# A change to a kernel

A Trainium2 kernel in raw Bass. Each change is traced through the code before it is run; then its result is given, and at the end why.

## The inputs

From the reference program:

~~~python
D_MODEL = 1024
BATCH = 1
SEQ = 256
DEPTH = 1
PLE_DIM = 256
D_CONF = D_MODEL // 2
D_SC = D_MODEL // 2
N_GROUPS_CONF = 8
N_GROUPS_SC = 8
CONF_KERNEL = 31
SC_KERNEL = 3
FFN_KERNEL = 3
D_FF = 2816
EPS = 1e-6
W_IN_COLS = 2 * D_CONF + 3 * D_SC + 2 * D_MODEL
HEAD_DIM = 64
SWA_Q_HEADS = 8
SWA_KV_HEADS = 2
SWA_GROUP = SWA_Q_HEADS // SWA_KV_HEADS
WINDOW = 128
DIFF_HEADS = 4
DIFF_V_DIM = 2 * HEAD_DIM
SWA_WIDTH = SWA_Q_HEADS * HEAD_DIM
DIFF_WIDTH = DIFF_HEADS * DIFF_V_DIM
MIX_WIDTH = SWA_WIDTH + DIFF_WIDTH
QA_COLS = SWA_Q_HEADS * HEAD_DIM
KA_COLS = SWA_KV_HEADS * HEAD_DIM
VA_COLS = SWA_KV_HEADS * HEAD_DIM
QB_COLS = DIFF_HEADS * 2 * HEAD_DIM
KB_COLS = DIFF_HEADS * 2 * HEAD_DIM
VB_COLS = DIFF_HEADS * DIFF_V_DIM
IN_COLS = QA_COLS + KA_COLS + VA_COLS + QB_COLS + KB_COLS + VB_COLS
Q_BLOCK = 128
D_FF_2 = 4 * D_MODEL
CONV_WIDTH = 3
_drawn_inputs = setup_inputs
def setup_inputs(seed=0):
    out = dict(first_inputs(seed))
    for name, value in second_inputs(seed + 1).items():
        if name != "x":
            out[name + "_2"] = value
    return out
def setup_inputs(seed=0):
    import zlib
    import numpy as np
    out = dict(_drawn_inputs(seed))
    spreads = {}
    factors = {'b_gate': 8.0,
     'ln_a_b': 4.768,
     'conv_f_b': 4.076,
     'g_ple': 5.335,
     'diff_lq1_2': 6.161,
     'diff_lk1_2': 5.218,
     'conv_b_2': 3.421,
     'diff_lq2_2': 64.0,
     'diff_lk2_2': 64.0}
    for name, (base, spread) in spreads.items():
        noise = np.random.default_rng([zlib.crc32(name.encode()), seed]).standard_normal(out[name].shape)
        drawn = base * np.exp(spread * noise) if base else spread * noise
        out[name] = __import__('jax').numpy.asarray(drawn.astype(out[name].dtype))
    for name, factor in factors.items():
        out[name] = (out[name] * factor).astype(out[name].dtype)
    return out
~~~

## The kernel

This version passes the check below. Parts that the changes do not touch are left out, as marked.

~~~python
import math
from contextlib import ExitStack
import numpy as np
import concourse.bass as bass
from concourse import mybir
P = 128
TOK = 256
D = 1024
DC = D // P
D_CONF = D_SC = 512
CK = D_CONF // P
TAPS_A, TAPS_B, TAPS_F = 31, 3, 3
D_FF = 2816
FC = D_FF // P
# ... lines 15 to 17 left out
HD = 64
EPS = 1e-6
SWA_HEADS, DIFF_HEADS = 8, 4
LAMBDA_INIT = 0.8 - 0.6 * math.exp(-0.3 * 0)
# ... lines 22 to 27 left out
UNIT0, BLOCKS, UNITS = {}, {}, {}
_n = 0
for _name, _units, _blocks in PHASES:
    UNIT0[_name], BLOCKS[_name], UNITS[_name] = _n, _blocks, _units
    _n += _units
N_UNITS = _n
RING = 4
LEAD = 3
# ... lines 36 to 78 left out
        IN2_TILE[_tile] = TILE0["in2"] + len(IN2_TILE)
    for _c in _step["y_chunks"]:
        IN2_TILE["y", _c] = TILE0["in2"] + len(IN2_TILE)
CHUNK0 = {}
_n = 0
# ... lines 84 to 90 stand in the diff
for _name in NORMS:
    for _c in range(CK if _name == "ln" else DC):
        for _key in [("final", _c), ("final_g", _c)] if _name == "final" else [(_name, _c)]:
            SQ[_key] = len(SQ) + 1
# ... lines 95 to 112 stand in the diff
            ("attn_pre_g_2", DC), ("swa_out_g_2", 4), ("diff_subln_g_2", 1), ("attn_post_g_2", DC),
            ("ffn_pre_g_2", DC), ("conv_w_2", 2 * FC2 * TAPS_F), ("conv_b_2", 2 * FC2),
            ("ffn_post_g_2", DC)]
COL = {}
_n = 0
for _name, _cols in VEC_COLS:
    COL[_name] = _n
# ... lines 120 to 157 left out
        r[t] = ("src_ready", CHUNK0["y"] + tile[1] + 1) if tile[0] == "y" else \
# ... lines 159 to 161 left out
def build(nc, d):
    f32, f32r = mybir.dt.float32, mybir.dt.float32r
    ALU, ACT, AX = mybir.AluOpType, mybir.ActivationFunctionType, mybir.AxisListType
    ds = bass.ds
    with ExitStack() as ctx:
        sem = lambda name: ctx.enter_context(nc.semaphore(name))
        at = [(nc.sbuf_base + 63) // 32 * 32]
        def sb(name, shape, dt=f32, offset=None):
            size = 4 * math.prod(shape[1:])
            size = (size + 31) // 32 * 32
            if offset is not None:
                return nc.alloc_sbuf_tensor_at(name, shape, dt, offset=offset)
            t = nc.alloc_sbuf_tensor_at(name, shape, dt, offset=at[0])
            at[0] += size
            return t
# ... lines 177 to 180 left out
        X = sb("X", [P, DC, TOK])
        branch = sb("branch", [P, DC, TOK])
        h_hi = sb("h_hi", [P, DC, TOK], f32r)
        h_lo = sb("h_lo", [P, DC, TOK], f32r)
        h2_hi, h2_lo = sb("h2_hi", [P, DC, TOK], f32r), sb("h2_lo", [P, DC, TOK], f32r)
        src = [sb(f"src{i}", [P, TOK]) for i in range(2)]
        tmp = [sb(f"tmp{i}", [P, TOK]) for i in range(4)]
        sq = [sb(f"sq{i}", [P, TOK]) for i in range(4)]
        sumsq = sb("sumsq", [P, 2, TOK])
        scales = sb("scales", [P, 2, TOK])
# ... lines 191 to 196 stand in the diff
        lexp = sb("lexp", [P, 2])
        neg_lam = sb("neg_lam", [P, 1])
        sinks = sb("sinks", [P, SWA_HEADS])
        mean_sq = sb("mean_sq", [P, 4])
        rstd_sq = sb("rstd_sq", [P, 2])
        rstd_in2 = sb("rstd_in2", [P, 2])
        rstd = sb("rstd", [P, 2])
        minus_half = sb("minus_half", [P, 8])
        zero = sb("zero", [P, 1])
        ev = [sb(f"ev{i}", [P, TOK]) for i in range(4)]
# ... lines 207 to 221 left out
        conv = place("conv", [P, CK, TOK])
# ... lines 223 to 225 left out
        a_hi, a_lo = place("a_hi", [P, CK, TOK], f32r), place("a_lo", [P, CK, TOK], f32r)
        mix = place("mix", [P, DC, TOK])
        p_raw = place("p_raw", [P, 2, TOK])
        lqk, lprod = place("lqk", [P, 4, HD]), place("lprod", [P, 2, HD])
        p_hi, p_lo = place("p_hi", [P, 2, TOK], f32r), place("p_lo", [P, 2, TOK], f32r)
# ... lines 231 to 246 left out
        y_ss = place("y_ss", [P, 5, 2])
        y_ms, y_rstd = place("y_ms", [P, 5, 2]), place("y_rstd", [P, 5, 2])
        bank = [ctx.enter_context(nc.psum_tensor(f"bank{i}", [P, 512], f32)) for i in range(8)]
        stat, rbc = bank[4], bank[5]
        a_pad = [bank[6], bank[7], bank[4], bank[5]]
# ... lines 252 to 258 stand in the diff
        unit_done = sem("unit_done")
        src_ready = sem("src_ready")
        op_hi, op_lo = sem("op_hi"), sem("op_lo")
        p_hi_ready, p_lo_ready = sem("p_hi_ready"), sem("p_lo_ready")
        sq_src = sem("sq_src")
# ... lines 264 to 270 left out
        h_hi_ready = sem("h_hi_ready")
        h_lo_ready = sem("h_lo_ready")
        scaled = sem("scaled")
        gg_ready = sem("gg_ready")
        rstd_ready = sem("rstd_ready")
        rbc_ready = sem("rbc_ready")
        memset_done = sem("memset_done")
        pool_const = sem("pool_const")
        lam_step, lam_exp = sem("lam_step"), sem("lam_exp")
        sig_ready = sem("sig_ready")
# ... lines 281 to 286 left out
        ln_step = sem("ln_step")
        silu_ready = sem("silu_ready")
# ... lines 289 to 310 left out
        out_dve, out_pool = sem("out_dve"), sem("out_pool")
        stored = sem("stored")
        def slot(u):
            return u % RING
# ... lines 315 to 322 stand in the diff
                    sp.wait_ge(lo_ready[s], n)
# ... lines 324 to 332 stand in the diff
                         .rearrange("p (c t) -> p c t", c=4)).then_inc(const_in, 16)
            sp.dma_start(sinks[:], d["sinks"].partition_broadcast(P)).then_inc(const_in, 16)
            for name, units, _ in PHASES:
                base = UNIT0[name]
                first = RING if name == "in" else 0
                full = (units - first) // RING
# ... lines 339 to 344 left out
            for c in range(DC):
                sp.wait_ge(out_dve if c % 2 else out_pool, c // 2 + 1)
                sp.dma_start(d["out"].rearrange("p (c t) -> p c t", c=DC)[:, c, :], X[:, c, :]
                             ).then_inc(stored, 16)
            sp.wait_ge(stored, 16 * DC)
        @block.gpsimd
        def _(pool):
            nc.gpsimd.memset(minus_half[:], -0.5).then_inc(pool_const, 1)
            pool.wait_ge(pool_const, 1)
            def rest_of_unit(u, it=0, blocks=None):
                if u < N_UNITS and on_pool(u):
                    s, n = slot(u), (blocks or unit_blocks(u)) * P
                    pool.wait_ge(hi_ready, RING * it + (u + 1))
                    nc.gpsimd.tensor_tensor(w_lo[s][:, 0:n], raw[s][:, 0:n],
                                            w_hi[s][:, 0:n].bitcast(f32), ALU.subtract
                                            ).then_inc(lo_ready[s], 1)
# ... lines 361 to 373 left out
                return pow_step, 1
            def after_small():
                pool.wait_ge(pow_step, steps[0])
            def power(name):
                pool.wait_ge(ms_ready, NORM[name] + 1)
                nc.gpsimd.tensor_tensor(rstd[:], mean_sq[:, 0:2], minus_half[:, 0:2], ALU.pow
                                        ).then_inc(rstd_ready, 1)
# ... lines 381 to 389 stand in the diff
            for j in range(RING):
                rest_of_unit(UNIT0["up"] + j + LEAD)
                if j == 0:
                    power("up")
            with pool.Fori(1, FC // 2, 1) as it:
                for j in range(RING):
# ... lines 396 to 415 left out
            pool.wait_ge(ms_ready, NORM["final"] + 1)
# ... lines 417 to 434 left out
            for n, step in enumerate(STEPS):
# ... lines 436 to 442 left out
                if 3 <= n < 3 + DC:
                    c = n - 3
                    if c == 0:
                        pool.wait_ge(h_lo_ready, DEFERRED0["in2"] + DC)
                        pool.wait_ge(scales_ready, SCALES["final"])
                        pool.wait_ge(vec_in, 16)
                    nc.gpsimd.tensor_scalar(X[:, c, :], X[:, c, :], vcol("g_final", c), None,
                                            ALU.mult).then_inc(x_final, 1)
# ... lines 451 to 485 left out
        def _(act):
            def round_unit(u, it=0, blocks=None):
                s, n = slot(u), (blocks or unit_blocks(u)) * P
                act.wait_ge(raw_in[s], 16 * it + 16 * (u // RING + 1))
                if u >= RING:
                    act.wait_ge(unit_done, RING * it + (u - RING + 1))
                nc.scalar.activation(w_hi[s][:, 0:n], raw[s][:, 0:n], ACT.Copy).then_inc(hi_ready, 1)
            def ahead(u):
                if u + LEAD < N_UNITS:
                    round_unit(u + LEAD)
            def square(name, c, source, scale=1.0):
                if c == 0:
                    if NORM.get(name, 0) > 0:
                        act.wait_ge(stat_ready, NORM[name])
                    to = sumsq[:, 1 if name == "final_g" else 0, :]
                else:
                    n = ADD[name, c]
                    if n > 4:
# ... lines 504 to 514 stand in the diff
                nc.scalar.activation(scales[:, 0:parts, :].rearrange("p s t -> p (s t)"),
                                     rbc[:, 0:parts * TOK], ACT.Copy).then_inc(scales_ready, 1)
# ... lines 517 to 538 stand in the diff
                                     ).then_inc(p_hi_ready, 1)
            for i in range(CK):
                for r in range(3):
                    u = 8 + 3 * i + r
                    ahead(u)
                    if r == 0:
                        act.wait_ge(unit_done, u + 1)
                        act.wait_ge(pad_ready, i + 1)
                        nc.scalar.activation(ev[i][:], bank[slot(u)][:, 0:TOK], ACT.Copy
# ... lines 548 to 553 stand in the diff
                if n == 1:
                    round_chunk(CHUNK0["s"] + CK - 1, s_hi[:, CK - 1, :])
                act.wait_ge(unit_done, u + 1)
                g, c, b = (gate_b, n, DC + n) if n < DC else (gate_a, n - DC, n - DC)
                nc.scalar.activation(g[:, c, :], bank[slot(u)][:, 0:TOK], ACT.Sigmoid,
# ... lines 559 to 580 stand in the diff
                    round_chunk(CHUNK0["mix"] + c, h2_hi[:, c, :])
            for c in range(DC):
                ahead(UNIT0["o"] + c)
                gained_and_squared("up", "up", c, vcol("g_ffn", c))
            def round_hidden(n0, j, q):
                act.wait_ge(src_ready, j + (n0 + 1))
                nc.scalar.activation(f_hi[:, ds(j, 1), :], src[q][:], ACT.Copy).then_inc(op_hi, 1)
            def gelu(name, j, q, per_pair):
                act.wait_ge(taps_done, 2 * per_pair * j + (TAPS_DONE0[name] + 2))
                nc.scalar.activation(ev[q][:], cg[q][:], ACT.Gelu_apprx_tanh).then_inc(gelu_ready, 1)
            def feed_forward(name, it, value_conv, w, b, first=False, last_blocks=None):
                base, t0, n0 = UNIT0[name], TILE0[name], FF_CHUNK0[name]
                per_pair = 2 if value_conv else 1
                for n in range(RING):
# ... lines 595 to 601 left out
                    if r == 0 or value_conv:
                        act.wait_ge(scaled, RING * it + (SCALED0[name] + n + 1))
                        col = per_pair * j + r
                        nc.scalar.activation((cg if r == 0 else cv)[q][:],
                                             bank[slot(t0 + n)][:, 0:TOK], ACT.Identity,
                                             bias=vcol(b, col), scale=vcol(w, 3 * col + 2)
# ... lines 608 to 610 left out
            up = ("conv_f_w", "conv_f_b")
# ... lines 612 to 628 left out
            act.wait_ge(gg_ready, 1)
            for c in range(DC):
# ... lines 631 to 634 left out
                act.wait_ge(scaled, SCALED0["gate"] + c + 1)
                if c >= 4:
                    act.wait_ge(res_step, c - 4 + 1)
                nc.scalar.activation(ev[c % 4][:], bank[slot(TILE0["gate"] + c)][:, 0:TOK],
                                     ACT.Sigmoid).then_inc(pg_ready, 1)
# ... lines 640 to 642 left out
            def copy_v(tile, unit):
# ... lines 644 to 652 left out
                else:
                    nc.scalar.activation(v_b[:, i, :], source[:], ACT.Copy,
                                         scale=rstd_in2[:, i:i + 1]).then_inc(v_ready, 1)
            def exps(m):
# ... lines 657 to 660 left out
                for b, (lo, hi) in enumerate(((0, P), (P, 3 * P))):
                    nc.scalar.activation(prob[m % 2][:, lo:hi], score[m % 2][:, lo:hi], ACT.Exp,
                                         bias=neg_max[:, m, b:b + 1],
                                         accum_out=row_sum[:, m, b:b + 1]).then_inc(exp_done, 1)
                if kind == "swa":
                    nc.scalar.activation(sink_exp[:, m, :], neg_max[:, m, :], ACT.Exp,
                                         bias=sinks[:, h:h + 1]).then_inc(sink_done, 1)
# ... lines 668 to 696 left out
            def keep_branch(name, norm, c, unit, gain):
                act.wait_ge(unit_done, unit + 1)
                source = bank[slot(TILE0[name] + c)][:, 0:TOK]
                square(norm, c, source)
                nc.scalar.activation(branch[:, c, :], source, ACT.Identity, bias=zero[:, 0:1],
                                     scale=vcol(gain, c)).then_inc(branch_ready, 1)
# ... lines 703 to 708 left out
            up2 = ("conv_w_2", "conv_b_2")
# ... lines 710 to 721 left out
        def _(dve):
            def rest_of_unit(u, it=0, blocks=None):
                if on_pool(u):
                    return
                s, n = slot(u), (blocks or unit_blocks(u)) * P
                dve.wait_ge(hi_ready, RING * it + (u + 1))
                nc.vector.tensor_tensor(w_lo[s][:, 0:n], raw[s][:, 0:n],
                                        w_hi[s][:, 0:n].bitcast(f32), ALU.subtract
                                        ).then_inc(lo_ready[s], 1)
            def ahead(u):
# ... lines 732 to 738 stand in the diff
                                               ).then_inc(h_lo_ready, 1)
            def mean_square(name):
                dve.wait_ge(stat_ready, NORM[name] + 1)
                if name == "final":
                    nc.vector.tensor_copy(mean_sq[:, 2:4], stat[:, 2:4])
                nc.vector.tensor_scalar(mean_sq[:, 0:2], stat[:, 0:2], EPS, None, ALU.add
                                        ).then_inc(ms_ready, 1)
            def scale_tile(name, n, t, u, it=0):
                dve.wait_ge(unit_done, RING * it + (u + 1))
                if isinstance(it, int) and n == 0:
                    dve.wait_ge(scales_ready, SCALES[name])
                tile = bank[slot(t)][:, 0:TOK]
                nc.vector.tensor_tensor(tile, tile, scales[:, 0, :], ALU.mult).then_inc(scaled, 1)
            def src_free(n):
                if n >= 2:
                    dve.wait_ge(op_lo, n - 1)
            def rest_of_chunk(n, hi, lo):
# ... lines 756 to 796 stand in the diff
                    tap = TAPS_A - 1 if k == 0 else k - 1
                    for r in range(2):
                        i = 2 * pair + r
                        w = vcol("conv_a_w", i * TAPS_A + tap)
# ... lines 801 to 805 left out
                        else:
                            dve.wait_ge(conv_step, 2 * n + r - 1)
                            nc.vector.scalar_tensor_tensor(conv[:, i, :], a_pad[i][:, tap:tap + TOK],
                                                           w, conv[:, i, :], ALU.mult, ALU.add
                                                           ).then_inc(conv_step, 1)
# ... lines 811 to 818 stand in the diff
                    if i >= 2:
                        dve.wait_ge(memset_done, 8)
# ... lines 821 to 827 stand in the diff
                                        ALU.subtract).then_inc(p_lo_ready, 1)
            for i in range(CK):
                for r in range(3):
                    u = 8 + 3 * i + r
                    ahead(u)
                    if r == 0 and i > 0:
                        rest_of_chunk(CHUNK0["s"] + i - 1, s_hi[:, i - 1, :], s_lo[:, i - 1, :])
                    if r == 1:
                        dve.wait_ge(sig_ready, CK + i + 1)
                        dve.wait_ge(unit_done, u + 1)
                        nc.vector.tensor_tensor(cv_pad[:, i, TAPS_B - 1:], bank[slot(u)][:, 0:TOK],
                                                ev[i][:], ALU.mult).then_inc(pad_ready, 1)
                    conv_beside(u)
                    if r == 2:
                        n, sc = CHUNK0["s"] + i, sconv[:, i % 2, :]
                        dve.wait_ge(pad_ready, CK + i + 1)
# ... lines 844 to 846 left out
                        for tap in (0, 1):
                            dve.wait_ge(sconv_step, 3 * i + 1 + tap)
                            nc.vector.scalar_tensor_tensor(sc, cv_pad[:, i, tap:tap + TOK],
                                                           vcol("conv_b_w", 3 * i + tap), sc,
                                                           ALU.mult, ALU.add).then_inc(sconv_step, 1)
                        dve.wait_ge(sconv_step, 3 * i + 3)
                        dve.wait_ge(unit_done, u + 1)
                        src_free(n)
                        nc.vector.tensor_tensor(src[n % 2][:], bank[slot(u)][:, 0:TOK], sc, ALU.mult
                                                ).then_inc(src_ready, 1)
            for n in range(2 * DC):
                ahead(20 + n)
                if n == 1:
                    rest_of_chunk(CHUNK0["s"] + CK - 1, s_hi[:, CK - 1, :], s_lo[:, CK - 1, :])
                conv_beside(20 + n)
# ... lines 862 to 897 stand in the diff
                    rest_of_chunk(CHUNK0["a"] + c - 2, a_hi[:, c - 2, :], a_lo[:, c - 2, :])
# ... lines 899 to 904 stand in the diff
                dve.wait_ge(unit_done, u + 1)
                dve.wait_ge(gates_ready, 2 * DC)
                nc.vector.tensor_tensor(gate_a[:, 2 * i:2 * i + 2, :],
                                        bank[slot(TILE0["a_out"] + i)][:],
                                        gate_a[:, 2 * i:2 * i + 2, :], ALU.mult
                                        ).then_inc(mix_step, 1)
                dve.wait_ge(mix_step, 4 + i + 1)
                for c in (2 * i, 2 * i + 1):
                    n = CHUNK0["mix"] + c
                    src_free(n)
                    nc.vector.tensor_tensor(src[n % 2][:], gate_a[:, c, :], mix[:, c, :], ALU.add
                                            ).then_inc(src_ready, 1)
# ... lines 917 to 934 left out
            def tap(name, k, tile, c, source, col, w):
# ... lines 936 to 939 left out
                nc.vector.scalar_tensor_tensor(c[:, k:TOK], source[:, 0:TOK - k],
                                               vcol(w, 3 * col + (2 - k)), c[:, k:TOK],
                                               ALU.mult, ALU.add).then_inc(taps_done, 1)
            def value_tap(name, k, j, q, w):
                tap(name, k, 2 * j + 1, cv[q], bank[slot(TILE0[name] + 2 * q + 1)], 2 * j + 1, w)
            def multiply(name, j, q, value_conv):
# ... lines 946 to 948 left out
                else:
                    dve.wait_ge(scaled, 2 * j + (SCALED0[name] + 2))
# ... lines 951 to 953 left out
                nc.vector.tensor_tensor(src[q][:], value, ev[q][:], ALU.mult
                                        ).then_inc(src_ready, 1)
# ... lines 956 to 1003 left out
                scale_tile("gate", c, TILE0["gate"] + c, UNIT0["gate"] + c)
# ... lines 1005 to 1011 left out
            def copy_qk(tile, unit):
# ... lines 1013 to 1016 left out
                scale = HD ** -0.5 if kind[0] == "q" else 1.0
# ... lines 1018 to 1170 left out
        sems = dict(pad_ready=pad_ready, sig_ready=sig_ready, src_ready=src_ready,
# ... lines 1172 to 1175 left out
        def _(pe):
            def bank_free(t, it=0, per_it=0):
                if t >= RING:
                    name, n = RELEASE[t - RING]
                    pe.wait_ge(sems[name], per_it * it + n)
            def unit_here(u, it=0):
                pe.wait_ge(lo_ready[slot(u)], it + (u // RING + 1))
            def products(ps, s, block0, ks, hi, lo, start, stop, ready=None):
                for n, k in enumerate(ks):
                    if ready is not None:
                        pe.wait_ge(*ready(k))
                    b = block0 + n
                    wh, wl = (w[s][:, b * P:(b + 1) * P] for w in (w_hi, w_lo))
                    nc.tensor.matmul(ps, wh, hi[:, k, :], start=start and n == 0, stop=False)
                    nc.tensor.matmul(ps, wh, lo[:, k, :], start=False, stop=False)
                    last = nc.tensor.matmul(ps, wl, hi[:, k, :], start=False,
                                            stop=stop and n == len(ks) - 1)
                return last
            def chunk_ready(name):
                return lambda k: (op_lo, CHUNK0[name] + k + 1)
            def deferred_ready(name):
                return lambda k: (h_lo_ready, DEFERRED0[name] + k + 1)
            def mean_squares(name):
                col = ones_over[:, 0:1] if name == "ln" else ones_over[:, P:P + 1]
                parts = ["final", "final_g"] if name == "final" else [name]
                pe.wait_ge(sum_ready, ADD[parts[-1], CK - 1 if name == "ln" else DC - 1])
                for n in range(len(parts)):
                    for b in range(2):
                        last = nc.tensor.matmul(stat[:, 2 * n + b:2 * n + b + 1],
                                                sumsq[:, n, b * P:(b + 1) * P], col,
                                                start=True, stop=True)
                last.then_inc(stat_ready, 1)
            def broadcast_rsqrt(name):
                pe.wait_ge(rstd_ready, NORM[name] + 1)
                for n, values in enumerate([rstd_in2, rstd] if name == "final" else [rstd]):
                    for b in range(2):
                        last = nc.tensor.transpose(
                            rbc[:, (2 * n + b) * P:(2 * n + b + 1) * P],
                            values[:, b:b + 1].broadcast_to([P, P]), ident[:])
                last.then_inc(rbc_ready, 1)
            def norm_stats(name):
                mean_squares(name)
                broadcast_rsqrt(name)
            def plain_units(name, count, hi, lo, ready, norm=None):
                for i in range(count):
                    u, t = UNIT0[name] + i, TILE0[name] + i
                    unit_here(u)
                    bank_free(t)
                    products(bank[slot(t)][:, 0:TOK], slot(u), 0, range(DC), hi, lo, True, True,
                             ready if i == 0 else None).then_inc(unit_done, 1)
                    if norm and i == 0:
# ... lines 1227 to 1236 stand in the diff
                    bank_free(24 + n, it, RING)
                    products(bank[slot(24 + n)][:, 0:TOK], slot(24 + n), 0, range(DC), h_hi, h_lo,
                             True, True).then_inc(unit_done, 1)
            def paired_units(name, i, k, hi, lo, ready):
                u, t = UNIT0[name] + i, TILE0[name] + i
                unit_here(u)
                bank_free(t)
                for half in range(2):
                    last = products(bank[slot(t)][:, half * TOK:(half + 1) * TOK], slot(u), half * k,
                                    range(k), hi, lo, True, True,
                                    ready if i == 0 and half == 0 else None)
# ... lines 1248 to 1255 stand in the diff
                            pe.wait_ge(conv_step, 4 * TAPS_A)
# ... lines 1257 to 1263 stand in the diff
            def up_units(name, it, first=False):
                per_it = {"up": (4, 2), "up2": (8, 8)}[name]
                for n in range(RING):
                    u, t = UNIT0[name] + n, TILE0[name] + n
                    unit_here(u, it)
# ... lines 1269 to 1272 left out
                    products(bank[slot(t)][:, 0:TOK], slot(u), 0, range(DC), h_hi, h_lo, True, True,
                             deferred_ready(name) if first and n == 0 else None
                             ).then_inc(unit_done, 1)
# ... lines 1276 to 1282 left out
            def down_tile(name, i, t, it, per_tile, ready=None):
                k = BLOCKS[name]
                for r in range(per_tile):
# ... lines 1286 to 1292 left out
                    products(bank[slot(t)][:, 0:TOK], slot(u), 0, range(k * r, k * r + k),
                             f_hi, f_lo, r == 0, r == per_tile - 1, ready).then_inc(unit_done, 1)
# ... lines 1295 to 1469 left out
~~~

## The check

Each version is built for the chip and then run in the instruction-level simulator with its race detector on. The run must end, and the outputs must be finite and agree with the reference within bounds. A version can fail by a data race, a semaphore race, a deadlock, NaN or inf, wrong values, a read of memory that it has not written, or a refusal by the build. The simulator fills memory that was never written with NaN and refuses most reads of bytes that still belong to an earlier tile.

## Change 1, to the kernel above

~~~diff
--- before.py
+++ after.py
@@ -84,7 +84,8 @@
 for _name, _chunks in [("h_in", DC), ("s", CK), ("a", CK), ("mix", DC), ("f", FC), ("y", DC), ("f2", FC2)]:
     CHUNK0[_name] = _n
     _n += _chunks
-DEFERRED0 = {"up": 0, "gate": DC, "in2": 2 * DC, "up2": 3 * DC}
+DEFERRED0 = {"in": 0, "up": DC, "gate": 2 * DC, "in2": 3 * DC, "up2": 4 * DC}
+IN_DEFERRED = 8
 NORMS = ["in", "ln", "up", "gate", "final", "post", "up2", "post2"]
 NORM = {name: i for i, name in enumerate(NORMS)}
 SQ, ADD = {}, {}
@@ -95,18 +96,23 @@
             if _c:
                 ADD[_key] = len(ADD) + 1
 SQ_SRC0 = {"up": 0, "gate": DC, "final": 2 * DC, "up2": 3 * DC}
-SCALES = {"up": 1, "gate": 2, "final": 3, "up2": 4}
-SCALED0 = {"up": 0, "gate": 2 * FC, "up2": 2 * FC + DC}
+SCALES = {"in": 1, "up": 2, "gate": 3, "final": 4, "up2": 5}
+SCALED0 = {"in": 0, "up": IN_DEFERRED, "gate": IN_DEFERRED + 2 * FC,
+           "up2": IN_DEFERRED + 2 * FC + DC}
 TAP0 = {"up": 0, "up2": FC}
 TAPS_DONE0 = {"up": 0, "up2": 2 * FC}
 GELU0 = {"up": 0, "up2": FC}
 FF_CHUNK0 = {"up": CHUNK0["f"], "up2": CHUNK0["f2"]}
-CONV_STEPS = [2 if 4 <= u < 8 else 1 if 8 <= u < 20 else 2 if 20 <= u < 36 else 3 if 36 <= u < 40
-              else 0 for u in range(44)]
+CONV_STEPS = [{5: 1, 6: 2, 7: 3}.get(u, 0) if u < 8 else (2 if u % 3 < 2 else 1) if u < 20 else
+              3 if u < 24 else 2 for u in range(36)]
+assert sum(CONV_STEPS) >= 2 * TAPS_A
+IN_CHUNKS = [[], [0], [1, 2], [3, 4], [5, 6], [7], [], []]
 def on_pool(u):
     if UNIT0["in2"] <= u < UNIT0["out2"]:
         return u % 2 == 1
-    return u >= UNIT0["up"] and u % RING == 3
+    if u < UNIT0["up"]:
+        return 4 <= u and (u % 2 == 1 or u == UNIT0["a_out"])
+    return u % RING == 3
 VEC_COLS = [("g_mix", DC), ("b_gate", 2 * DC), ("conv_a_w", CK * TAPS_A), ("conv_a_b", CK),
             ("ln_a_g", CK), ("ln_a_b", CK), ("conv_b_w", CK * TAPS_B), ("g_ffn", DC),
             ("conv_f_w", FC * TAPS_F), ("conv_f_b", FC), ("g_ple", DC), ("g_final", DC),
@@ -191,6 +197,7 @@
         gg = sb("gg", [P, DC])
         vec = sb("vec", [P, N_VEC])
         ident = sb("ident", [P, P])
+        g_first = sb("g_first", [P, DC])
         ones_over = sb("ones_over", [P, P + 1])
         dist = sb("dist", [P, 2, 3 * P])
         lsum = sb("lsum", [P, 2])
@@ -252,7 +259,9 @@
         score_ps, probT_ps, pv_ps = [bank[6], bank[7]], bank[4], bank[5]
         def vcol(name, i):
             return vec[:, ds(COL[name] + i, 1)]
-        x_in, vec_in, const_in, p_in = sem("x_in"), sem("vec_in"), sem("const_in"), sem("p_in")
+        x_in = [sem(f"x_in{i}") for i in range(4)]
+        g_first_in, ident_in = sem("g_first_in"), sem("ident_in")
+        vec_in, const_in, p_in = sem("vec_in"), sem("const_in"), sem("p_in")
         raw_in = [sem(f"raw_in{i}") for i in range(RING)]
         hi_ready = sem("hi_ready")
         lo_ready = [sem(f"lo_ready{i}") for i in range(RING)]
@@ -315,8 +324,6 @@
         block = ctx.enter_context(nc.Block())
         @block.sync
         def _(sp):
-            sp.dma_start(X[:], d["x"].rearrange("p (c t) -> p c t", c=DC)).then_inc(x_in, 16)
-            sp.dma_start(vec[:], d["vec"]).then_inc(vec_in, 16)
             def load(name, i, wait):
                 s, n = wait
                 if n is not None:
@@ -324,9 +331,20 @@
                 sp.dma_start(raw[s][:, 0:BLOCKS[name] * P],
                              d["w_" + name][ds(i, 1)].rearrange("a p n -> (a p) n")
                              ).then_inc(raw_in[s], 16)
-            for i in range(RING):
-                load("in", i, (i, None))
-            sp.dma_start(ident[:], d["ident"]).then_inc(const_in, 16)
+            def load_x(n):
+                sp.dma_start(X[:, 2 * n:2 * n + 2, :], d["x"].rearrange("p (c t) -> p c t", c=DC)
+                             [:, 2 * n:2 * n + 2, :]).then_inc(x_in[n], 16)
+            sp.dma_start(g_first[:], d["vec"][:, COL["g_mix"]:COL["g_mix"] + DC]
+                         ).then_inc(g_first_in, 16)
+            load_x(0)
+            load("in", 0, (0, None))
+            for n in range(1, 4):
+                load_x(n)
+            load("in", 1, (1, None))
+            load("in", 2, (2, None))
+            sp.dma_start(ident[:], d["ident"]).then_inc(ident_in, 16)
+            load("in", 3, (3, None))
+            sp.dma_start(vec[:], d["vec"]).then_inc(vec_in, 16)
             sp.dma_start(p_raw[:], d["p"].rearrange("p (c t) -> p c t", c=2)).then_inc(p_in, 16)
             sp.dma_start(dist[:], d["dist"].rearrange("p (c t) -> p c t", c=2)).then_inc(const_in, 16)
             sp.dma_start(lqk[:], d["lqk"].partition_broadcast(P)
@@ -381,9 +399,15 @@
             for c in range(DC):
                 add_square("in", c)
             power("in")
+            for u in range(1, UNIT0["b_out"] + 1):
+                rest_of_unit(u + LEAD)
             for c in range(CK):
                 add_square("ln", c)
+            for u in (1, 2):
+                rest_of_unit(UNIT0["b_out"] + u + LEAD)
             power("ln")
+            for u in range(UNIT0["b_out"] + 3, UNIT0["o"]):
+                rest_of_unit(u + LEAD)
             for c in range(DC):
                 rest_of_unit(UNIT0["o"] + c + LEAD)
                 add_square("up", c)
@@ -504,11 +528,13 @@
                         act.wait_ge(sum_ready, n - 4)
                     to = sq[(n - 1) % 4][:]
                 nc.scalar.activation(to, source, ACT.Square, scale=scale).then_inc(sq_ready, 1)
+            def gained(name, c, gain):
+                nc.scalar.activation((h2_hi if name in ("in", "in2") else h_hi)[:, c, :],
+                                     X[:, c, :], ACT.Identity, bias=zero[:, 0:1], scale=gain
+                                     ).then_inc(h_hi_ready, 1)
             def gained_and_squared(norm, name, c, gain):
                 act.wait_ge(sq_src, SQ_SRC0[norm] + c + 1)
-                nc.scalar.activation((h2_hi if name == "in2" else h_hi)[:, c, :], X[:, c, :],
-                                     ACT.Identity, bias=zero[:, 0:1], scale=gain
-                                     ).then_inc(h_hi_ready, 1)
+                gained(name, c, gain)
                 square(norm, c, X[:, c, :])
             def keep_scales(name, parts=1):
                 act.wait_ge(rbc_ready, NORM[name] + 1)
@@ -517,22 +543,31 @@
             def round_chunk(n, hi):
                 act.wait_ge(src_ready, n + 1)
                 nc.scalar.activation(hi, src[n % 2][:], ACT.Copy).then_inc(op_hi, 1)
-            act.wait_ge(x_in, 16)
+            act.wait_ge(memset_done, 1)
+            act.wait_ge(g_first_in, 16)
+            for c in range(DC):
+                act.wait_ge(x_in[c // 2], 16)
+                gained("in", c, g_first[:, c:c + 1])
+                if c == 1:
+                    round_unit(0)
+            for u in (1, 2):
+                round_unit(u)
             for c in range(DC):
                 square("in", c, X[:, c, :])
-            for u in range(LEAD):
-                round_unit(u)
-            for c in range(DC):
-                round_chunk(CHUNK0["h_in"] + c, h_hi[:, c, :])
+            for u in range(3):
+                ahead(u)
+            keep_scales("in")
+            for u in range(IN_DEFERRED):
+                if u >= 3:
+                    ahead(u)
+                if u % 2:
+                    act.wait_ge(scaled, u + 1)
+                    nc.scalar.activation(ev[u // 2][:], bank[slot(u)][:, 0:TOK], ACT.Sigmoid
+                                         ).then_inc(sig_ready, 1)
+                for c in IN_CHUNKS[u]:
+                    round_chunk(CHUNK0["h_in"] + c, h_hi[:, c, :])
             act.wait_ge(lam_step, 2)
             nc.scalar.activation(lexp[:], lsum[:], ACT.Exp).then_inc(lam_exp, 1)
-            act.wait_ge(vec_in, 16)
-            for u in range(8):
-                ahead(u)
-                if u % 2:
-                    act.wait_ge(unit_done, u + 1)
-                    nc.scalar.activation(ev[u // 2][:], bank[slot(u)][:, 0:TOK], ACT.Sigmoid
-                                         ).then_inc(sig_ready, 1)
             act.wait_ge(p_in, 16)
             for c in range(2):
                 nc.scalar.activation(p_hi[:, c, :], p_raw[:, c, :], ACT.Copy
@@ -548,6 +583,7 @@
                                              ).then_inc(sig_ready, 1)
                     if r == 1 and i > 0:
                         round_chunk(CHUNK0["s"] + i - 1, s_hi[:, i - 1, :])
+            act.wait_ge(vec_in, 16)
             for n in range(2 * DC):
                 u = 20 + n
                 ahead(u)
@@ -559,22 +595,37 @@
                                      bias=vcol("b_gate", b)).then_inc(gates_ready, 1)
             for i in range(4):
                 ahead(UNIT0["b_out"] + i)
-            for i in range(4):
-                ahead(UNIT0["ple"] + i)
+                if i == 0:
+                    for c in range(CK):
+                        act.wait_ge(ln_step, c + 1)
+                        square("ln", c, conv[:, c, :])
+            def keep_embedding(i):
                 act.wait_ge(unit_done, UNIT0["ple"] + i + 1)
                 nc.scalar.activation(branch[:, 2 * i:2 * i + 2, :].rearrange("p c t -> p (c t)"),
                                      bank[slot(TILE0["ple"] + i)][:], ACT.Copy
                                      ).then_inc(branch_ready, 1)
-                if i == 1:
-                    for c in range(CK):
-                        act.wait_ge(ln_step, c + 1)
-                        square("ln", c, conv[:, c, :])
-            for c in range(CK):
-                act.wait_ge(ln_step, CK + 2 * c + 2)
-                nc.scalar.activation(ev[c][:], conv[:, c, :], ACT.Sigmoid).then_inc(silu_ready, 1)
-                if c > 0:
-                    round_chunk(CHUNK0["a"] + c - 1, a_hi[:, c - 1, :])
-            round_chunk(CHUNK0["a"] + CK - 1, a_hi[:, CK - 1, :])
+            def affine(c):
+                act.wait_ge(ln_step, CK + c + 1)
+                gain, bias = vcol("ln_a_g", c), vcol("ln_a_b", c)
+                nc.scalar.activation(ev[c][:], conv[:, c, :], ACT.Sigmoid, bias=bias, scale=gain)
+                nc.scalar.activation(tmp[c][:], conv[:, c, :], ACT.Identity, bias=bias, scale=gain
+                                     ).then_inc(silu_ready, 1)
+            ahead(UNIT0["ple"])
+            affine(0)
+            keep_embedding(0)
+            ahead(UNIT0["ple"] + 1)
+            affine(1)
+            round_chunk(CHUNK0["a"], a_hi[:, 0, :])
+            keep_embedding(1)
+            affine(2)
+            round_chunk(CHUNK0["a"] + 1, a_hi[:, 1, :])
+            affine(3)
+            round_chunk(CHUNK0["a"] + 2, a_hi[:, 2, :])
+            ahead(UNIT0["ple"] + 2)
+            round_chunk(CHUNK0["a"] + 3, a_hi[:, 3, :])
+            keep_embedding(2)
+            ahead(UNIT0["ple"] + 3)
+            keep_embedding(3)
             for i in range(4):
                 ahead(UNIT0["a_out"] + i)
                 for c in (2 * i, 2 * i + 1):
@@ -732,7 +783,7 @@
                 if u + LEAD < N_UNITS:
                     rest_of_unit(u + LEAD)
             def gained_rest(name, c, gain):
-                hi, lo = (h2_hi, h2_lo) if name == "in2" else (h_hi, h_lo)
+                hi, lo = (h2_hi, h2_lo) if name in ("in", "in2") else (h_hi, h_lo)
                 dve.wait_ge(h_hi_ready, DEFERRED0[name] + c + 1)
                 nc.vector.scalar_tensor_tensor(lo[:, c, :], X[:, c, :], gain,
                                                hi[:, c, :].bitcast(f32), ALU.mult, ALU.subtract
@@ -756,41 +807,19 @@
                 dve.wait_ge(op_hi, n + 1)
                 nc.vector.tensor_tensor(lo, src[n % 2][:], hi.bitcast(f32), ALU.subtract
                                         ).then_inc(op_lo, 1)
-            def normed_chunks(name, chunk0, gain):
-                dve.wait_ge(rbc_ready, NORM[name] + 1)
-                for c in range(DC):
-                    n = chunk0 + c
-                    src_free(n)
-                    nc.vector.scalar_tensor_tensor(src[n % 2][:], X[:, c, :], vcol(gain, c),
-                                                   rbc[:, 0:TOK], ALU.mult, ALU.mult
-                                                   ).then_inc(src_ready, 1)
-                    if c > 0:
-                        rest_of_chunk(n - 1, h_hi[:, c - 1, :], h_lo[:, c - 1, :])
-                rest_of_chunk(chunk0 + DC - 1, h_hi[:, DC - 1, :], h_lo[:, DC - 1, :])
+            nc.vector.memset(zero[:], 0.0).then_inc(memset_done, 1)
             nc.vector.memset(ones_over[:, 0:P], 1.0 / D_CONF).then_inc(memset_done, 1)
             nc.vector.memset(ones_over[:, P:P + 1], 1.0 / D).then_inc(memset_done, 1)
             for i in (0, 1):
                 nc.vector.memset(a_pad[i][:, 0:TAPS_A - 1], 0.0).then_inc(memset_done, 1)
             nc.vector.memset(cv_pad[:, :, 0:TAPS_B - 1], 0.0).then_inc(memset_done, 1)
-            nc.vector.memset(zero[:], 0.0).then_inc(memset_done, 1)
-            mean_square("in")
-            dve.wait_ge(vec_in, 16)
-            nc.vector.tensor_tensor(gg[:], vec[:, COL["g_final"]:COL["g_final"] + DC],
-                                    vec[:, COL["attn_pre_g_2"]:COL["attn_pre_g_2"] + DC], ALU.mult
-                                    ).then_inc(gg_ready, 1)
-            for u in range(LEAD):
+            dve.wait_ge(g_first_in, 16)
+            for c in range(DC):
+                gained_rest("in", c, g_first[:, c:c + 1])
+                if c == 1:
+                    rest_of_unit(0)
+            for u in (1, 2):
                 rest_of_unit(u)
-            normed_chunks("in", CHUNK0["h_in"], "g_mix")
-            for i in (2, 3):
-                nc.vector.memset(a_pad[i][:, 0:TAPS_A - 1], 0.0).then_inc(memset_done, 1)
-            dve.wait_ge(const_in, 64)
-            nc.vector.tensor_tensor(lprod[:], lqk[:, 0:4:2, :], lqk[:, 1:4:2, :], ALU.mult
-                                    ).then_inc(lam_step, 1)
-            dve.wait_ge(lam_step, 1)
-            nc.vector.reduce_sum(lsum[:], lprod[:], axis=AX.X).then_inc(lam_step, 1)
-            dve.wait_ge(lam_exp, 1)
-            nc.vector.scalar_tensor_tensor(neg_lam[:], lexp[:, 1:2], LAMBDA_INIT, lexp[:, 0:1],
-                                           ALU.subtract, ALU.subtract).then_inc(lam_step, 1)
             def conv_steps(first, last):
                 for n in range(first, min(last, 2 * TAPS_A)):
                     pair, k = divmod(n, TAPS_A)
@@ -811,8 +840,23 @@
             def conv_beside(u):
                 first = sum(CONV_STEPS[:u])
                 conv_steps(first, first + CONV_STEPS[u])
-            for u in range(8):
+            for u in (0, 1):
                 ahead(u)
+            mean_square("in")
+            ahead(2)
+            for u in range(IN_DEFERRED):
+                if u >= 3:
+                    ahead(u)
+                scale_tile("in", u, u, u)
+                if u == 0:
+                    for i in (2, 3):
+                        nc.vector.memset(a_pad[i][:, 0:TAPS_A - 1], 0.0).then_inc(memset_done, 1)
+                for c in IN_CHUNKS[u]:
+                    n = CHUNK0["h_in"] + c
+                    src_free(n)
+                    nc.vector.scalar_tensor_tensor(src[n % 2][:], X[:, c, :], g_first[:, c:c + 1],
+                                                   scales[:, 0, :], ALU.mult, ALU.mult
+                                                   ).then_inc(src_ready, 1)
                 if u % 2:
                     i = u // 2
                     dve.wait_ge(sig_ready, i + 1)
@@ -821,7 +865,22 @@
                     nc.vector.tensor_tensor(a_pad[i][:, TAPS_A - 1:TAPS_A - 1 + TOK],
                                             bank[slot(u - 1)][:, 0:TOK], ev[i][:], ALU.mult
                                             ).then_inc(pad_ready, 1)
+                for c in IN_CHUNKS[u]:
+                    rest_of_chunk(CHUNK0["h_in"] + c, h_hi[:, c, :], h_lo[:, c, :])
+                if u == 5:
+                    dve.wait_ge(vec_in, 16)
                 conv_beside(u)
+            nc.vector.tensor_tensor(gg[:], vec[:, COL["g_final"]:COL["g_final"] + DC],
+                                    vec[:, COL["attn_pre_g_2"]:COL["attn_pre_g_2"] + DC], ALU.mult
+                                    ).then_inc(gg_ready, 1)
+            dve.wait_ge(const_in, 48)
+            nc.vector.tensor_tensor(lprod[:], lqk[:, 0:4:2, :], lqk[:, 1:4:2, :], ALU.mult
+                                    ).then_inc(lam_step, 1)
+            dve.wait_ge(lam_step, 1)
+            nc.vector.reduce_sum(lsum[:], lprod[:], axis=AX.X).then_inc(lam_step, 1)
+            dve.wait_ge(lam_exp, 1)
+            nc.vector.scalar_tensor_tensor(neg_lam[:], lexp[:, 1:2], LAMBDA_INIT, lexp[:, 0:1],
+                                           ALU.subtract, ALU.subtract).then_inc(lam_step, 1)
             for c in range(2):
                 dve.wait_ge(p_hi_ready, c + 1)
                 nc.vector.tensor_tensor(p_lo[:, c, :], p_raw[:, c, :], p_hi[:, c, :].bitcast(f32),
@@ -862,36 +921,30 @@
             for i in range(4):
                 u = UNIT0["b_out"] + i
                 ahead(u)
-                conv_beside(u)
                 dve.wait_ge(unit_done, u + 1)
                 dve.wait_ge(gates_ready, DC)
                 nc.vector.tensor_tensor(mix[:, 2 * i:2 * i + 2, :],
                                         bank[slot(TILE0["b_out"] + i)][:],
                                         gate_b[:, 2 * i:2 * i + 2, :], ALU.mult
                                         ).then_inc(mix_step, 1)
-            for i in range(4):
-                ahead(UNIT0["ple"] + i)
-                if i == 1:
+                if i == 0:
                     dve.wait_ge(mean_ready, 1)
                     for c in range(CK):
                         nc.vector.tensor_tensor(conv[:, c, :], conv[:, c, :], rbc[:, 0:TOK],
                                                 ALU.subtract).then_inc(ln_step, 1)
-            mean_square("ln")
+                if i == 2:
+                    mean_square("ln")
+            ahead(UNIT0["ple"])
             dve.wait_ge(rbc_ready, NORM["ln"] + 1)
-            def layer_normed(c):
-                nc.vector.tensor_tensor(conv[:, c, :], conv[:, c, :], rbc[:, 0:TOK], ALU.mult
-                                        ).then_inc(ln_step, 1)
-                dve.wait_ge(ln_step, CK + 2 * c + 1)
-                nc.vector.tensor_scalar(conv[:, c, :], conv[:, c, :], vcol("ln_a_g", c),
-                                        vcol("ln_a_b", c), ALU.mult, ALU.add).then_inc(ln_step, 1)
             def silu_chunk(c):
                 n = CHUNK0["a"] + c
                 dve.wait_ge(silu_ready, c + 1)
                 src_free(n)
-                nc.vector.tensor_tensor(src[n % 2][:], conv[:, c, :], ev[c][:], ALU.mult
+                nc.vector.tensor_tensor(src[n % 2][:], tmp[c][:], ev[c][:], ALU.mult
                                         ).then_inc(src_ready, 1)
             for c in range(CK):
-                layer_normed(c)
+                nc.vector.tensor_tensor(conv[:, c, :], conv[:, c, :], rbc[:, 0:TOK], ALU.mult
+                                        ).then_inc(ln_step, 1)
                 if c > 0:
                     silu_chunk(c - 1)
                 if c > 1:
@@ -899,6 +952,8 @@
             silu_chunk(CK - 1)
             for c in (CK - 2, CK - 1):
                 rest_of_chunk(CHUNK0["a"] + c, a_hi[:, c, :], a_lo[:, c, :])
+            for i in range(1, 4):
+                ahead(UNIT0["ple"] + i)
             for i in range(4):
                 u = UNIT0["a_out"] + i
                 ahead(u)
@@ -1227,10 +1282,20 @@
                         mean_squares(norm)
                     if norm and i == 1:
                         broadcast_rsqrt(norm)
-            pe.wait_ge(memset_done, 2)
-            pe.wait_ge(const_in, 64)
-            norm_stats("in")
-            plain_units("in", 24, h_hi, h_lo, chunk_ready("h_in"))
+            for u in range(24):
+                unit_here(u)
+                bank_free(u)
+                early = u < IN_DEFERRED
+                ready = deferred_ready("in") if u == 0 else \
+                    chunk_ready("h_in") if u == IN_DEFERRED else None
+                products(bank[slot(u)][:, 0:TOK], slot(u), 0, range(DC), h2_hi if early else h_hi,
+                         h2_lo if early else h_lo, True, True, ready).then_inc(unit_done, 1)
+                if u == 1:
+                    pe.wait_ge(memset_done, 3)
+                    mean_squares("in")
+                if u == 2:
+                    pe.wait_ge(ident_in, 16)
+                    broadcast_rsqrt("in")
             with pe.Fori(0, 3, 1) as it:
                 for n in range(RING):
                     unit_here(24 + n, it)
@@ -1248,8 +1313,6 @@
                 last.then_inc(unit_done, 1)
             for i in range(4):
                 paired_units("b_out", i, CK, s_hi, s_lo, chunk_ready("s"))
-            for i in range(4):
-                paired_units("ple", i, 2, p_hi, p_lo, lambda k: (p_lo_ready, k + 1))
                 if i == 0:
                     for c in range(CK):
                         if c == 0:
@@ -1257,7 +1320,11 @@
                         last = nc.tensor.matmul(rbc[:, 0:TOK], ones_over[:, 0:P], conv[:, c, :],
                                                 start=c == 0, stop=c == CK - 1)
                     last.then_inc(mean_ready, 1)
-            norm_stats("ln")
+                if i == 2:
+                    mean_squares("ln")
+            broadcast_rsqrt("ln")
+            for i in range(4):
+                paired_units("ple", i, 2, p_hi, p_lo, lambda k: (p_lo_ready, k + 1))
             for i in range(4):
                 paired_units("a_out", i, CK, a_hi, a_lo, chunk_ready("a"))
             plain_units("o", DC, h2_hi, h2_lo, chunk_ready("mix"))
~~~

### Trace

1. The hunks in diff order:
- Tables: `DEFERRED0`, `SCALES` and `SCALED0` gain `"in"`, `CONV_STEPS` shrinks to 36 entries, and `IN_CHUNKS` is new. `on_pool` now takes odd units from 4 up to `up`, plus `a_out`'s first.
- Buffers and semaphores: `g_first` [P, 8]; `x_in` becomes four semaphores; `g_first_in` and `ident_in` are new.
- SP: X arrives in four pieces, weight loads interleave with them, and `ident` leaves `const_in`.
- Pool: `rest_of_unit` loops around the `in` and `ln` work.
- ACT: `gained("in")` into `h2_hi`, `keep_scales("in")`, sigmoid after `scaled`, the `vec_in` wait moved, LN squares moved into `b_out`, `affine` into `ev` and `tmp`.
- DVE: `zero` memset first, `gained_rest`, `scale_tile("in")`, lambda work after the loop, LN split.
- PE: units 0-7 on `h2`, the rest on `h_hi`; stats after units 1 and 2; LN stats inside `b_out`, and `ple` after the LN broadcast.

2. Are the first operands ready? SP fills `g_first` from `vec` columns 0-7, since `g_mix` comes first. ACT waits `memset_done` 1, now the `zero` memset, then `g_first_in` 16 and `x_in[c // 2]` 16. One DMA uses each of these DMA semaphores, so 16 means all of it landed. DVE waits `g_first_in` itself and `h_hi_ready` c+1, which follows ACT's read of X. PE reads `h2` behind `h_lo_ready` k+1. `ones_over` is memsets 2 and 3, and PE waits 3. `ident` is behind `ident_in`. Every first read is covered.

3. Can the opening cycle? ACT rounds units 0, 1, 2 and squares X. `ahead(0..2)` rounds 3, 4, 5, where 4 and 5 need `unit_done` 1 and 2. PE runs units 0 and 1 before `mean_squares("in")`, so those arrive. DVE does the rest of 3 and 4 (`hi_ready` 4, 5), then `mean_square`. Pool's `power("in")` precedes its unit 5. PE runs unit 2, already split by DVE, and then `broadcast_rsqrt`. ACT's `keep_scales` opens `scales_ready` 1. No edge points back.

4. Bank 4 is both `stat` and `a_pad[2]`; bank 5 is both `rbc` and `a_pad[3]`. Does the late memset hit a live bank? It stands after `scale_tile("in", 0, 0, 0)`, whose `scales_ready` wait follows ACT's read of `rbc`, PE's transposes and DVE's read of `stat`. The memsets total 6 + 2 = 8, matching `memset_done` 8 for i >= 2.

5. The `in` loop, with trips u=0, 1, 3, 5, 7. At u=1 DVE scales tile 1 (`scaled` 2) and writes src chunk 0; ACT takes the sigmoid after `scaled` 2, then rounds chunk 0. DVE's pad multiply reads bank 0 behind `sig_ready` 1, which follows `scaled` 2 and so tile 0's scaling. At u=3 chunks 3 and 4 need `op_lo` 2 and 3, issued at u=2. ACT's round of 6 needs `unit_done` 3. At u=5 chunk 7 needs `op_lo` 6, from u=4; ACT's round of 8 needs `unit_done` 5. At u=7 Pool supplies the low part of unit 7 after `hi_ready` 8. The hidden `RELEASE` entries are not guessed at; their natural signals, sigmoid for odd and pad for even, both follow the scaling.

6. Is the value right? The scale multiplies each token column, and the product is linear in X, so scaling after the matmul agrees. Units 8 and up use `g * x * scales` from `h_hi` behind `op_lo` 1-8. Both normalise once.

7. Convolution count: units 5, 6, 7 give 6; units 8-19 give four groups of 5, so 20; units 20-23 give 12; units 24-35 give 24. The sum is 62 = 2 * 31, so `conv_step` can reach 124 by unit 35. `vec_in` is waited for at u=5 before the first tap, and pads 1-3 exist there. ACT's first printed `vcol` read comes after its moved `vec_in` wait.

8. Two engines now raise one `lo_ready[s]`. Can they race? Slot 1 has unit 1 (DVE), then 5 (Pool); slot 0 has 40 (DVE), 44 (Pool), 48 (DVE). The later split waits for `hi_ready` of a round that waits `unit_done` of the earlier unit, and PE waited for the earlier `lo_ready` to run it. Each pair is ordered. Coverage: Pool's loops name units 4-39, 40-41, 42-50, then 51-58; DVE names 3 onward without a gap. `on_pool` assigns each exactly once.

9. LN inside `b_out` (36-39). Unit 36 ends, PE writes the means to `rbc` after `conv_step` 124, and DVE subtracts (`ln_step` 1-4). ACT has rounded 39 and then squares; Pool splits 39, then adds. PE runs 37 and 38, then `mean_squares("ln")`. Unit 40's round waits behind the squares, but PE does not need 40 yet. DVE reaches `mean_square("ln")` after unit 38. Pool passes 41 (ACT's i=2 round, `unit_done` 38) and runs `power`. PE runs 39 and broadcasts. The rewrite of `rbc` follows the subtracts through the squares' waits. No cycle.

10. LN tail. DVE's multiplies raise `ln_step` to 5-8, matching `CK + c + 1`. ACT: `affine(0)`, `keep_embedding(0)` (`unit_done` 41), round 44, `affine(1)`, round chunk 0, `keep_embedding(1)`, and so on. DVE at c=2 waits `silu_ready` 2, then `op_hi` for chunk 0; ACT delivers both before it needs `ln_step` 8. PE's units 40-43 have splits from DVE (40, 42) and Pool (41, 43), neither stuck behind `silu_ready`: 42 is split before the `rbc_ready` wait. Chunk 3's rounding follows round 45, which needs `unit_done` 42, and PE gives it. It drains.

11. The sigmoid in `affine` carries no increment; the next activation's `silu_ready` must cover `ev[c]`. The Trainium skill's PSUM page calls ScalarE's queue strict FIFO, and engine-attached updates fire on instruction completion. It does not separately promise that the earlier write has landed. The printed DVE pair in `mean_square("final")` relies on the same shape. This stays a small residual risk.

12. `ev[c]` reuse: the last DVE reads precede `pad_ready` 8 and the `ln_step` chain. `tmp`'s other users are left out; its new readers are on DVE before the `a` chunks.

13. `const_in` now carries dist, lqk and sinks, 48 in all, matching DVE's wait. Any other wait on it is unseen. Lambda runs after the loop: DVE raises `lam_step` to 2, ACT waits for it only after its own loop, and then gives `lam_exp`.

14. Could the `place` layout alias `conv` with `lqk` or `lprod`, or `p_hi` with `a_hi`, whose lifetimes now overlap? The offsets are left out, so no fault can be derived. `g_first` adds 32 bytes per partition; the total cannot be formed. Five more semaphores are small against the 256 on the core, of which some are reserved.

15. Forecast: no printed line yields a fault. The riskiest new access is the late memset on banks 4 and 5 beside the statistics, closed by `dve.wait_ge(scales_ready, SCALES[name])`. What remains is hidden placement, `tmp` reuse and the un-signalled sigmoid. The version is expected to pass.

Verdict before the run: it passes the check (chance of passing: 83 in 100).

### Result

The version passed the check.

## Why change 1 passed

A near version deadlocked:

~~~text
DeadlockException: Deadlock detected!
simulate(): machine quiescent with 48 timeline(s) still parked — deadlock:
  core 0 I-1035: parked on SemWait { wait: SyncWait { sync_type: semaphore, id: 126, ant_name: Some("sum_ready"), wait_mode: sem_ge_imm, wait_value: Some(1), wait_reg: None }, receive_overhead_ns: 8 }
  core 0 I-2354: parked on SemWait { wait: SyncWait { sync_type: semaphore, id: 113, ant_name: Some("hi_ready"), wait_mode: sem_ge_imm, wait_value: Some(5), wait_reg: None }, receive_overhead_ns: 7 }
[cut]
~~~

From that version to this one:

~~~diff
--- before.py
+++ after.py
@@ -112,5 +112,5 @@
         return u % 2 == 1
     if u < UNIT0["up"]:
-        return 4 <= u and (u % 2 == 1 or u == UNIT0["a_out"]) or u == 3
+        return 4 <= u and (u % 2 == 1 or u == UNIT0["a_out"])
     return u % RING == 3
 VEC_COLS = [("g_mix", DC), ("b_gate", 2 * DC), ("conv_a_w", CK * TAPS_A), ("conv_a_b", CK),
@@ -397,5 +397,4 @@
                 nc.gpsimd.tensor_tensor(rstd[:], mean_sq[:, 0:2], minus_half[:, 0:2], ALU.pow
                                         ).then_inc(rstd_ready, 1)
-            rest_of_unit(3)
             for c in range(DC):
                 add_square("in", c)
~~~

The easiest place to break is the opening handshake between ACT and Pool. ACT squares all eight X chunks before `for u in range(3): ahead(u)` rounds unit 3. `sq` has four buffers, so at c=5 `ADD` gives n=5 and `act.wait_ge(sum_ready, n - 4)` needs `sum_ready` 1, from Pool's `add_square("in", c)`. Pool must therefore add squares before it waits for any round that follows them. Here it does: `return 4 <= u and (...)` keeps unit 3 off Pool, and the loop with `rest_of_unit(u + LEAD)` stands after `power("in")`. DVE splits unit 3 in `ahead(0)`.

The near version added `or u == 3` and put `rest_of_unit(3)` before the adds. That call waits for `hi_ready` 4, the round of unit 3, which ACT issues only after its squares. ACT needs `sum_ready` 1, Pool needs `hi_ready` 4: a cycle on every schedule. I-1035, parked on `sum_ready` 1, is likely ACT's square at c=5. I-2354, parked on `hi_ready` 5, is likely DVE: `ahead(0)` skips unit 3 there and `ahead(1)` waits for unit 4. Pool's wait is not in the printed part of the message. The rule comes from the code: program order on each engine plus these two waits.

The trace in hindsight. The forecast was right. Step 3 decided it: it puts `power("in")` before Pool's unit 5 and gives units 3 and 4 to DVE. It never names `sum_ready` or the four `sq` buffers, so the edge that the near version closed into a cycle was left unexamined; "No edge points back" is true but not fully shown. Steps 5, 12 and 14 touched left-out lines (`RELEASE`, `tmp` users, `place` offsets); the pass shows no fault there in the simulator. It also reported no race for step 11's sigmoid without an increment; the chip was not run.

To carry over. When a unit's split moves to another engine or ahead of that engine's other work, check that its wait does not need a round which the rounding engine issues only after waiting for that other work, here the adds that free the four `sq` buffers.
